# A change to a kernel

A Trainium2 kernel in raw Bass. Each change is traced through the code before it is run; then its result is given, and at the end why.

## The inputs

From the reference program:

~~~python
D_MODEL = 1024
BATCH = 1
SEQ = 1024
DEPTH = 1
DEC_BATCH = 8
DEC_SEQ = 1
PAST_LEN = 8192
PAGE_SIZE = 128
RWKV_HEAD_DIM = 64
RWKV_HEADS = D_MODEL // RWKV_HEAD_DIM
RWKV_WIDTH = RWKV_HEADS * RWKV_HEAD_DIM
LORA_DECAY = max(32, int(round(1.8 * D_MODEL ** 0.5 / 32)) * 32)
LORA_ICLR = max(32, int(round(1.8 * D_MODEL ** 0.5 / 32)) * 32)
LORA_VRES = max(32, int(round(1.3 * D_MODEL ** 0.5 / 32)) * 32)
RWKV_GN_EPS = 64e-5
GLA_HEADS = 4
GLA_KEY_WIDTH = D_MODEL // 2
GLA_VAL_WIDTH = D_MODEL
GLA_DK = GLA_KEY_WIDTH // GLA_HEADS
GLA_DV = GLA_VAL_WIDTH // GLA_HEADS
GLA_GATE_RANK = 16
GLA_GATE_NORMALIZER = 16.0
GLA_CHUNK = 64
GLA_NORM_EPS = 1e-5
FFN_HIDDEN = ((((8 * D_MODEL + 2) // 3) + 255) // 256) * 256
NORM_EPS = 1e-6
SHIFT_SIZES = (RWKV_WIDTH, RWKV_WIDTH, RWKV_WIDTH, LORA_DECAY, LORA_ICLR)
REST_SIZES = (GLA_KEY_WIDTH, GLA_KEY_WIDTH, GLA_VAL_WIDTH, GLA_GATE_RANK, D_MODEL, D_MODEL)
N_SHIFT = sum(SHIFT_SIZES)
def setup_inputs(seed: int = 0) -> dict:
    key = jax.random.key(seed)
    ks = iter(jax.random.split(key, 40))
    f32 = jnp.float32
    def nrm(shape, scale):
        return jax.random.normal(next(ks), shape, f32) * scale
    def unif(shape, lo, hi):
        return jax.random.uniform(next(ks), shape, f32, lo, hi)
    L, Lv, D = DEPTH, DEPTH - 1, D_MODEL
    return {
        'x_prompt': nrm((BATCH, SEQ, D), 1.0),
        'x_sample': nrm((DEC_BATCH, DEC_SEQ, D), 1.0),
        'state_shift': nrm((L, DEC_BATCH, D), 1.0),
        'state_wkv': nrm((L, DEC_BATCH, RWKV_HEADS, RWKV_HEAD_DIM, RWKV_HEAD_DIM), 0.05),
        'state_gla': nrm((L, DEC_BATCH, GLA_HEADS, GLA_DK, GLA_DV), 0.05),
        'norm_mix': 1.0 + nrm((L, D), 0.05),
        'w_in': nrm((L, D, N_IN), D ** -0.5),
        'mu_shift': unif((L, N_SHIFT), 0.0, 1.0),
        'rwkv_w0': unif((L, RWKV_WIDTH), -6.0, -1.0),
        'rwkv_w2': nrm((L, LORA_DECAY, RWKV_WIDTH), 0.5 * LORA_DECAY ** -0.5),
        'rwkv_a0': nrm((L, RWKV_WIDTH), 0.1),
        'rwkv_a2': nrm((L, LORA_ICLR, RWKV_WIDTH), 0.5 * LORA_ICLR ** -0.5),
        'rwkv_k_k': 0.85 + nrm((L, RWKV_WIDTH), 0.05),
        'rwkv_k_a': 1.0 + nrm((L, RWKV_WIDTH), 0.05),
        'rwkv_r_k': nrm((L, RWKV_HEADS, RWKV_HEAD_DIM), 0.1),
        'rwkv_lnx_g': 1.0 + nrm((L, RWKV_WIDTH), 0.05),
        'rwkv_lnx_b': nrm((L, RWKV_WIDTH), 0.01),
        'vres_w1': nrm((Lv, D, LORA_VRES), D ** -0.5),
        'vres_mu': unif((Lv, LORA_VRES), 0.0, 1.0),
        'vres_w2': nrm((Lv, LORA_VRES, RWKV_WIDTH), 0.5 * LORA_VRES ** -0.5),
        'vres_v0': nrm((Lv, RWKV_WIDTH), 0.1),
        'gla_a2': nrm((L, GLA_GATE_RANK, GLA_KEY_WIDTH), GLA_GATE_RANK ** -0.5),
        'gla_ab': nrm((L, GLA_KEY_WIDTH), 0.01),
        'gla_norm_g': 1.0 + nrm((L, GLA_DV), 0.05),
        'w_o': nrm((L, D, D), D ** -0.5),
        'norm_ffn': 1.0 + nrm((L, D), 0.05),
        'ffn_w_gu': nrm((L, D, 2 * FFN_HIDDEN), D ** -0.5),
        'ffn_w_down': nrm((L, FFN_HIDDEN, D), FFN_HIDDEN ** -0.5),
        'norm_final': 1.0 + nrm((D,), 0.05),
    }
def setup_inputs(seed=0):
    import zlib
    import numpy as np
    out = dict(_drawn_inputs(seed))
    spreads = {}
    factors = {'rwkv_lnx_b': 8.0, 'gla_ab': 8.0}
    for name, (base, spread) in spreads.items():
        noise = np.random.default_rng([zlib.crc32(name.encode()), seed]).standard_normal(out[name].shape)
        drawn = base * np.exp(spread * noise) if base else spread * noise
        out[name] = jnp.asarray(drawn.astype(out[name].dtype))
    for name, factor in factors.items():
        out[name] = (out[name] * factor).astype(out[name].dtype)
    return out
~~~

## The kernel

This version passes the check below. Parts that the changes do not touch are left out, as marked.

~~~python
from contextlib import ExitStack
# ... lines 2 to 7 stand in the diff
AX_X = mybir.AxisListType.X
P = 128
D = 1024
KT = D // P
T = 1024
NS = 8
TS = T + NS
XC = T + 2 * NS
HD = 64
NP = D // P
# ... lines 18 to 22 left out
VT = DV // P
CG = 128
NG = T // CG
F = 2816
FT = F // P
# ... lines 28 to 34 left out
TB = [(0, 344), (344, 344), (688, 344)]
PB = [(0, 342), (342, 342), (684, 340)]
LEVELS = [2, 4, 8, 16, 32]
C_ONES, C_BONES, C_ID, C_IDS, C_NIDS = 0, 128, 256, 384, 448
# ... lines 39 to 44 left out
C_DELTA = C_CAUSAL + 128
C_EPS = C_DELTA + NS
NCONST = C_EPS + 3
# ... lines 48 to 51 left out
W_LORA = 4096
WP = 4224
G_Q, G_K, G_V, G_B = 0, 1024, 2048, 4096
WG = 6144
# ... lines 56 to 61 stand in the diff
            return ctx.enter_context(nc.semaphore(name))
        def at(off, *dims):
            n = 1
            for d in dims:
                n *= d
            assert off + n <= 53200
            v = arena[:, off:off + n]
            if len(dims) == 1:
                return v
            names = "abcd"[:len(dims)]
            return v.rearrange("p (" + " ".join(names) + ") -> p " + " ".join(names),
                               **{names[j]: dims[j] for j in range(1, len(dims))})
        XN = at(0, KT, XC)
        MG = at(8320, KT, TS)
        WB = at(16576, WG)
        PAR = at(22720, NP, NPAR)
# ... lines 78 to 82 left out
        SMALL = 23960
        CON = at(24832, NCONST)
        ONES = CON[:, C_ONES:C_ONES + 128]
        BONES = CON[:, C_BONES:C_BONES + 128]
        IDF = CON[:, C_ID:C_ID + 128]
# ... lines 88 to 95 stand in the diff
        N_WLO = at(A0 + 3096, KT, 128)
        N_T0 = at(A0 + 4120, 1 + XC)
        N_WGLO = at(A0 + 5168, KT, 16)
        o = A0
# ... lines 100 to 129 left out
        o = A0
# ... lines 131 to 140 left out
        PPB = [at(aofs + 1024 * j, 8, 2 * CR) for j in range(2)]
        KE = at(take(T), T)
        ldofs = take(TS)
        LD = at(ldofs, TS)
# ... lines 145 to 150 stand in the diff
        GTB = [at(epofs, 8, 2 * CR), at(16576 + WP, 8, 2 * CR)]
        RK = at(take(TS), TS)
        TG = at(take(TS), TS)
        O = at(take(T), T)
# ... lines 155 to 169 left out
        assert max(gla_end, pair_end) <= 53200, (gla_end, pair_end)
        Q_R, Q_KP, Q_V, Q_KK, Q_KA, Q_W = range(6)
        SV = at(SMALL, 6, NP, NS)
        SB = at(SMALL + 384, NP, NS)
        STG = at(SMALL + 448, NP, NS)
# ... lines 175 to 200 stand in the diff
        x_loaded, con_loaded, par_loaded = sem("x_loaded"), sem("con_loaded"), sem("par_loaded")
        lo_w_loaded = sem("lo_w_loaded")
        done = [sem(f"bank{b}_done") for b in range(3)]
        out_of = [sem(f"bank{b}_evacuated") for b in range(3)]
        sq_ready, sq_used, rs_ready, xn_ready = sem("sq_ready"), sem("sq_used"), sem("rs_ready"), sem("xn_ready")
        v_step = sem("vector_step")
# ... lines 207 to 245 left out
        merged = sem("pair_merged")
        pairs_over = sem("pairs_over")
# ... lines 248 to 267 left out
        st_loaded = sem("sample_state_loaded")
        sv_done = sem("sample_values_transposed")
        sv_ready = sem("sample_values_ready")
        pool_step = sem("gpsimd_step")
        sa_step = sem("sample_vector_step")
        so_ready, so_done = sem("sample_out_ready"), sem("sample_out_transposed")
        osq_ready = sem("sample_root_ready")
# ... lines 275 to 292 stand in the diff
        J_GLA, PER_GLA = 3, 6
        J_PAIR, PER_PAIR = J_GLA + GH * PER_GLA, 10
        J_WO = J_PAIR + NP * PER_PAIR
        J_N2 = J_WO + KT + 1
        J_FFN = J_N2
        J_DOWN = J_FFN + 2 * FT
        J_N3 = J_DOWN + KT + 1
# ... lines 300 to 304 left out
        ends = {(job, b): slot(m) for m, (job, b, kt, n) in enumerate(PRODUCTS) if kt == n - 1}
# ... lines 306 to 311 left out
        def _(sp):
# ... lines 313 to 319 left out
            sp.dma_start(GAINS, gains[:, :, :]).then_inc(par_loaded, 16)
            sp.dma_start(MULO[:, 0:1], mu_lo[:, :]).then_inc(par_loaded, 16)
            sp.dma_start(GPAR, glapar[:, :]).then_inc(par_loaded, 16)
            with sp.Fori(0, GH) as h:
                sp.wait_ge(done[2], h * PER_GLA + (J_GLA - 1))
                sp.dma_start(WB, w_gla[h, :, :]).then_inc(gw_loaded, 16)
                sp.dma_start(GA2[0:16, :], w_gla2[h, :, :]).then_inc(gw_loaded, 16)
            sp.wait_ge(done[2], J_PAIR - 1)
            sp.dma_start(WB[:, 0:WP], w_pair[0, :, :]).then_inc(pw, 16)
# ... lines 329 to 364 stand in the diff
            sp.wait_ge(g_stored, 32 * GH)
            sp.wait_ge(s_stored, 16 * NP)
            sp.wait_ge(shift_stored, 16)
            sp.wait_ge(stored, 16 * (1 + KT))
        @block.gpsimd
        def _(pool):
            pool.wait_ge(xn_ready, KT)
            pool.dma_start(shT[:, :, :], XN[:, :, T - 1:TS]).then_inc(shift_stored, 16)
            with pool.Fori(0, GH) as h:
# ... lines 374 to 387 left out
            nc.gpsimd.tensor_tensor(S1, QQ[:, Q_V, :].unsqueeze(2).to_broadcast([P, HD, HD]),
                                    QQ[:, Q_KP, :].unsqueeze(1).to_broadcast([P, HD, HD]), ALU.mult).then_inc(pool_step, 1)
        @block.tensor
        def _(pe):
            def mm(out, lhsT, rhs, start, stop):
                return nc.tensor.matmul(out, lhsT, rhs, start=start, stop=stop)
            def gate(s, value):
                pe.wait_ge(s, value)
                pe.nop(nofuse=True)
# ... lines 397 to 417 left out
            with pe.Fori(0, GH) as h:
# ... lines 419 to 421 left out
                for b, (c0, n) in enumerate(XT):
                    gate(out_of[b], j0)
                    mm(bank[b][:, 0:n], GA2[0:16, :], GLO[0:16, c0:c0 + n], True, True).then_inc(done[b], 1)
# ... lines 425 to 459 left out
                for c in range(NG):
                    gate(g_sp, h * (NG + 1) + (c + 1))
                    mm(bank[4][:, 0:DV], KTM[:, c, :], VTM[:, c, :], True, True).then_inc(g_sps, 1)
# ... lines 463 to 470 left out
                mm(bank[3][0:NS, 0:P], GK_[:, T:TS], IDF, True, True).then_inc(g_kst, 1)
# ... lines 472 to 511 left out
            def chunk_step(i, c, stage):
# ... lines 513 to 519 left out
                if stage == 1:
# ... lines 521 to 523 left out
                    mm(bank[4][:, 0:HD], YB[c // 8][:, c % 8, :], RH, True, True).then_inc(u_done, 1)
# ... lines 525 to 537 left out
            def head_sums(src, blocks, before):
                for b, (c0, n) in enumerate(blocks):
                    gate(out_of[b], before)
                    mm(bank[b][:, 0:n], BONES, src[:, c0:c0 + n], True, True).then_inc(done[b], 1)
# ... lines 542 to 550 left out
            def chunk_products(i, previous):
# ... lines 552 to 589 left out
                for lv in range(len(LEVELS)):
# ... lines 591 to 608 left out
                    for hf in range(2):
# ... lines 610 to 619 left out
                        for c in range(8):
                            cc = 8 * hf + c
                            last = mm(bank[YBANK[hf]][:, c * CR:(c + 1) * CR], PPB[hf][:, c, :], Y[:, cc, :], True, True)
# ... lines 623 to 630 left out
            with pe.Fori(1, NP) as i:
                for s in range(SLOTS):
                    chunk_step(i - 1, s // 3, s % 3)
                    for m in range(len(PRODUCTS)):
                        if slot(m) == s:
                            projection(i, m)
# ... lines 637 to 662 stand in the diff
                    for b, (c0, n) in enumerate(TB):
                        if kt == 0:
                            pe.wait_ge(out_of[b], before)
                        last = mm(bank[b][:, 0:n], ONES, bufs[kt % 2][:, c0:c0 + n], kt == 0, kt == KT - 1)
                        if kt == KT - 1:
                            last.then_inc(done[b], 1)
# ... lines 669 to 693 stand in the diff
            def f(out, in_, func, bias=0.0, scale=1.0):
                return nc.scalar.activation(out, in_, func, bias=bias, scale=scale)
            for kt in range(KT):
                if kt == 0:
# ... lines 698 to 700 left out
                f(N_SQ[kt % 2], XN[:, kt, 0:TS], ACT.Square).then_inc(sq_ready, 1)
            act.wait_ge(con_loaded, 16)
            act.wait_ge(par_loaded, 16 * 5)
            for b, (c0, n) in enumerate(TB):
                act.wait_ge(done[b], J_NORM)
                f(N_RS[:, c0:c0 + n], bank[b][:, 0:n], ACT.Sqrt, EPS[0], 1.0 / D).then_inc(out_of[b], 1)
            for b, (c0, n) in enumerate(XB):
                act.wait_ge(done[b], J_LO)
                f(N_T0[:, 1 + c0:1 + c0 + n], bank[b][:, 0:n], ACT.Copy, scale=MULO[:, 0:1]).then_inc(mu_ready, 1)
            for b, (c0, n) in enumerate(XB):
                act.wait_ge(done[b], J_GLO)
                nc.scalar.copy(GLO[0:16, c0:c0 + n], bank[b][0:16, 0:n]).then_inc(out_of[b], 1)
            act.wait_ge(lo_ready, 1)
            f(LO[0:64, 0:TS], LO[0:64, 0:TS], ACT.Tanh).then_inc(a_step, 1)
            with act.Fori(0, GH) as h:
# ... lines 716 to 721 left out
                f(E0, E0, ACT.Exp, scale=-1.0).then_inc(a_step, 1)
                act.wait_ge(a_step, h + 2)
                f(E0, E0, ACT.Ln, bias=1.0).then_inc(g_ln, 1)
                for vt in range(VT):
                    for b, (c0, n) in enumerate(XT):
                        act.wait_ge(done[b], j0 + (2 + vt))
                        f(TGB[:, vt, c0:c0 + n], bank[b][:, 0:n], ACT.Tanh, scale=0.5).then_inc(out_of[b], 1)
                act.wait_ge(g_scan, h + 1)
                f(EPG, GB, ACT.Exp, scale=1.0 / GATE_NORM).then_inc(g_exp, 1)
                f(EMG, GB, ACT.Exp, scale=-1.0 / GATE_NORM).then_inc(g_exp, 1)
                f(GDM, GDE, ACT.Exp, scale=1.0 / GATE_NORM).then_inc(g_exp, 1)
                f(GAS, LA[:, T:TS], ACT.Exp, scale=1.0 / GATE_NORM).then_inc(g_exp, 1)
                for tt in range(9):
                    rows = P if tt < 8 else NS
                    act.wait_ge(g_vps, h * 9 + (tt + 1))
                    nc.scalar.copy(VTM[0:rows, tt, :], bank[3 + tt % 2][0:rows, 0:DV]).then_inc(g_v, 1)
                for q in range(2):
                    act.wait_ge(g_kt, h * 2 + (q + 1))
                    nc.scalar.copy(KTM[:, 4 * q:4 * q + 4, :].rearrange("p a b -> p (a b)"), bank[5][:, :]).then_inc(g_ktm, 1)
                for c in range(NG):
                    act.wait_ge(g_sp, h * (NG + 1) + (c + 1))
                    f(SF, SP[c % 2], ACT.Copy, scale=GF[:, c:c + 1]).then_inc(g_sf, 1)
# ... lines 744 to 747 left out
                nc.scalar.copy(GKS[0:NS, :], bank[3][0:NS, 0:P]).then_inc(g_ksm, 1)
                act.wait_ge(g_os, h + 1)
                nc.scalar.copy(OG[:, :, T:TS], bank[6][:, 0:VT * NS].rearrange("p (a b) -> p a b", b=NS)).then_inc(g_og, 1)
                act.wait_ge(g_og, h * (NG + 1) + NG + 1)
                f(GSQ, OG, ACT.Square).then_inc(g_sq, 1)
                for b, (c0, n) in enumerate(TB):
                    act.wait_ge(done[b], j0 + 6)
                    f(E0[:, c0:c0 + n], bank[b][:, 0:n], ACT.Sqrt, EPS[2], 1.0 / DV).then_inc(out_of[b], 1)
            def first_phase(i, s):
                j0 = base(i)
                def tanh(dst, job, b, bias):
                    c0, n = XT[b]
                    act.wait_ge(done[b], j0 + JOB[job])
                    f(dst[:, c0:c0 + n], bank[b][:, 0:n], ACT.Tanh, CUR[:, bias:bias + 1], 0.5).then_inc(out_of[b], 1)
                def mix(job, b, mu):
# ... lines 763 to 766 left out
                    f(T0[:, 1 + c0:1 + c0 + n], bank[b][:, 0:n], ACT.Copy, scale=CUR[:, mu:mu + 1]).then_inc(mu_ready, 1)
                def squares_of_k():
                    act.wait_ge(out_of[2], j0 + 3)
                    f(EM, K, ACT.Square, scale=CUR[:, P_KK:P_KK + 1]).then_inc(ksq, 1)
                def root(b):
                    c0, n = TB[b]
                    act.wait_ge(done[b], j0 + JOB["N"])
                    f(EM[:, c0:c0 + n], bank[b][:, 0:n], ACT.Sqrt).then_inc(out_of[b], 1)
                def decays():
                    act.wait_ge(ldr, i + 1)
                    f(EP[:, :, 1:65], B.rearrange("p (c t) -> p c t", t=CR), ACT.Exp).then_inc(ept, 1)
                    f(SV[:, Q_W, i, :], LD[:, T:TS], ACT.Exp).then_inc(ept, 1)
                def inverse_decays():
                    act.wait_ge(kk_ready, i + 1)
                    f(EM[:, 0:T], B, ACT.Exp, scale=-1.0).then_inc(ept, 1)
# ... lines 782 to 797 left out
            def chunk_side(i, s):
                c = s // 3
                if s % 3 == 0:
                    act.wait_ge(s_ready, i * (NC + 1) + (c + 1))
                    f(SD, SS[c % 2], ACT.Copy, scale=DC[:, c:c + 1]).then_inc(s_scaled, 1)
                if s % 3 == 2 and c % 8 == 7:
                    act.wait_ge(o_done, i * NC + (c + 1))
                    nc.scalar.copy(O[:, (c - 7) * CR:(c + 1) * CR], bank[6 + c // 8][:, :]).then_inc(o_ready, 1)
            def norm_square(i, job):
                act.wait_ge(out_of[2], job)
                f(EM[:, 0:T], O, ACT.Square).then_inc(var_sq, 1)
            def norm_root(i, job):
                for b, (c0, n) in enumerate(PB):
                    act.wait_ge(done[b], job)
                    f(EM[:, c0:c0 + n], bank[b][:, 0:n], ACT.Sqrt, EPS[1], 1.0 / HD).then_inc(out_of[b], 1)
            def second_phase(i, previous):
# ... lines 814 to 825 left out
                for lv in range(len(LEVELS) + 1):
                    for hf in range(2):
                        act.wait_ge(inv_yr, i * 11 + (1 if lv == 0 else 2 * lv + hf))
                        for e in range(2):
                            r = slice(64 * e, 64 * e + 64)
                            nc.scalar.copy(YB[hf][r, :, r], Y[r, 8 * hf:8 * hf + 8, :]).then_inc(inv_yb, 1)
                    for b, (c0, n) in enumerate(XT):
                        if lv != (3, 4, 4)[b]:
                            continue
                        if previous and b == 0:
                            act.wait_ge(merged, i)
                        act.wait_ge(done[b], job + 1)
                        f(TG[:, c0:c0 + n], bank[b][:, 0:n], ACT.Tanh, scale=0.5).then_inc(out_of[b], 1)
# ... lines 839 to 842 left out
            with act.Fori(1, NP) as i:
                act.wait_ge(p_start, i + 1)
                for s in range(SLOTS):
                    chunk_side(i - 1, s)
                    first_phase(i, s)
                first_phase(i, SLOTS)
# ... lines 849 to 885 stand in the diff
            steps = [0]
            def step(ins):
                ins.then_inc(v_step, 1)
                steps[0] += 1
                dve.wait_ge(v_step, steps[0])
            def loop_step(i, per):
# ... lines 892 to 896 left out
                def end(passes):
                    assert n[0] == per, n[0]
# ... lines 899 to 917 left out
            def shift(dst, t0, rest, ready, job):
                for b, (c0, n) in enumerate(XB):
                    dve.wait_ge(mu_ready, ready(b))
                    m = min(n, T - c0)
                    ins = V_.scalar_tensor_tensor(dst[:, c0:c0 + m], bank[b][:, 0:m], rest, t0[:, c0:c0 + m],
                                                  ALU.mult, ALU.add)
                    if b == 2:
                        ins = V_.scalar_tensor_tensor(dst[:, T:TS], bank[b][:, T - c0:TS - c0], rest,
# ... lines 926 to 934 left out
            with dve.Fori(0, GH) as h:
# ... lines 936 to 949 left out
                V_.tensor_tensor(B3, B3, each(GDE, CG), ALU.subtract).then_inc(g_scan, 1)
# ... lines 951 to 954 left out
                for b, (c0, n) in enumerate(XT):
                    dve.wait_ge(done[b], j0 + 4)
                    m = min(n, T - c0)
                    ins = V_.tensor_tensor(GK_[:, c0:c0 + m], bank[b][:, 0:m], EMG[:, c0:c0 + m], ALU.mult)
# ... lines 959 to 961 left out
                for b, (c0, n) in enumerate(XT):
                    dve.wait_ge(done[b], j0 + 5)
                    m = min(n, T - c0)
                    ins = V_.scalar_tensor_tensor(GQ_[:, c0:c0 + m], bank[b][:, 0:m], DK ** -0.5, EPG[:, c0:c0 + m],
# ... lines 966 to 1005 left out
            def first_phase(i, s, st):
# ... lines 1007 to 1018 left out
                def shift_block(dst, job, b, rest):
# ... lines 1020 to 1022 left out
                    ins = V_.scalar_tensor_tensor(dst[:, c0:c0 + m], bank[b][:, 0:m], par1(rest), T0[:, c0:c0 + m],
                                                  ALU.mult, ALU.add)
                    if b == 2:
                        ins = V_.scalar_tensor_tensor(dst[:, T:TS], bank[b][:, T - c0:TS - c0], par1(rest),
# ... lines 1027 to 1085 left out
            def merge(i, job, part, st):
# ... lines 1087 to 1094 left out
                if part == 4:
# ... lines 1096 to 1098 left out
                    V_.tensor_tensor(MG[:, i, 0:T], MG[:, i, 0:T], O, ALU.add).then_inc(merged, 1)
            def second_phase(i, previous, st):
# ... lines 1101 to 1128 left out
                V_.tensor_tensor(X_, over(IDS, NC), X_, ALU.subtract).then_inc(inv_xr, 1)
                V_.tensor_tensor(Y, over(IDS, NC), Y, ALU.subtract).then_inc(inv_yr, 1)
                for lv in range(len(LEVELS)):
# ... lines 1132 to 1142 left out
                    for hf in range(2):
                        cs = slice(8 * hf, 8 * hf + 8)
                        if lv < len(LEVELS) - 1:
                            dve.wait_ge(inv_xd, i * 8 + (2 * lv + hf + 1))
                            V_.tensor_tensor(X_[:, cs, :], X_[:, cs, :],
                                             bank[5 + hf][:, :].rearrange("p (c t) -> p c t", t=CR),
                                             ALU.subtract).then_inc(inv_xr, 1)
                        dve.wait_ge(inv_yd, i * 10 + (2 * lv + hf + 1))
                        V_.tensor_tensor(Y[:, cs, :], Y[:, cs, :],
                                         bank[YBANK[hf]][:, :].rearrange("p (c t) -> p c t", t=CR),
                                         ALU.subtract).then_inc(inv_yr, 1)
# ... lines 1154 to 1169 left out
            for s in range(SLOTS + 1):
                first_phase(0, s, step)
            second_phase(0, False, step)
            with dve.Fori(1, NP) as i:
# ... lines 1174 to 1180 left out
                end(NP - 1)
            for s in range(SLOTS):
                chunk_side(NP - 1, s)
            centre(NP - 1, J_WO - 1, step)
            for part in range(5):
                merge(NP - 1, J_WO, part, step)
# ... lines 1187 to 1192 stand in the diff
                return QQ[:, q, :]
            step(V_.tensor_tensor(S2, S0, over(vec(Q_KK), HD), ALU.mult))
            step(V_.tensor_reduce(SA, S2, AX_X, ALU.add))
            step(V_.tensor_tensor(S2, each(SA, HD), over(vec(Q_KA), HD), ALU.mult))
            step(V_.tensor_tensor(S0, S0, over(vec(Q_W), HD), ALU.mult))
            step(V_.tensor_tensor(S0, S0, S2, ALU.subtract))
            dve.wait_ge(pool_step, 1)
            V_.tensor_tensor(S0, S0, S1, ALU.add).then_inc(state_new, 1)
            dve.wait_ge(state_new, 1)
            step(V_.tensor_tensor(S2, S0, over(vec(Q_R), HD), ALU.mult))
            step(V_.tensor_reduce(OO, S2, AX_X, ALU.add))
            step(V_.tensor_reduce(ST[:, 0:1], OO, AX_X, ALU.add))
            step(V_.tensor_scalar(ST[:, 1:2], ST[:, 0:1], 1.0 / HD, None, ALU.mult))
            step(V_.tensor_scalar(OO, OO, ST[:, 1:2], None, ALU.subtract))
            step(V_.tensor_tensor(OSQ, OO, OO, ALU.mult))
            V_.tensor_reduce(ST[:, 3:4], OSQ, AX_X, ALU.add).then_inc(sa_step, 1)
            dve.wait_ge(osq_ready, 1)
            step(V_.reciprocal(ST[:, 5:6], ST[:, 4:5]))
            for e in range(2):
                V_.tensor_scalar(O2[0:64, e * HD:(e + 1) * HD], OO[64 * e:64 * e + 64, :],
                                 ST[64 * e:64 * e + 64, 5:6], None, ALU.mult).then_inc(so_ready, 1)
            dve.wait_ge(a_step, 2 + GH)
            step(V_.tensor_tensor(SO, SO, each(PAR[:, :, P_LNG], NS), ALU.mult))
            step(V_.tensor_tensor(SO, SO, each(PAR[:, :, P_LNB], NS), ALU.add))
# ... lines 1217 to 1248 stand in the diff
def constants():
    import numpy as np
    c = np.zeros((P, NCONST), np.float32)
    t = np.arange(P) % HD
    j = np.arange(CR)
    eye = np.eye(HD, dtype=np.float32)
    c[:, C_ONES:C_ONES + 128] = 1
    c[:, C_BONES:C_BONES + 128] = np.arange(P)[:, None] // HD == np.arange(P)[None] // HD
    c[:, C_ID:C_ID + 128] = np.eye(P)
# ... lines 1258 to 1262 left out
    head = (np.arange(P)[:, None] // HD == np.arange(P)[None] // HD)
# ... lines 1264 to 1269 left out
    for n, m in enumerate(LEVELS):
        off = (t[:, None] // (2 * m) == j[None] // (2 * m)) & (t[:, None] // m > j[None] // m)
# ... lines 1272 to 1315 left out
        "w_o": np.stack([tiles(a["w_o"][0], m * 128, 128) for m in range(KT)]),
        "w_gu": np.stack([np.concatenate([tiles(wgu, f * 128, 128), tiles(wgu, F + f * 128, 128)], 1)
                          for f in range(FT)]),
        "w_d": np.stack([tiles(wd, m * 128, 128) for m in range(KT)]),
# ... lines 1320 to 1337 left out
~~~

## The check

Each version is built for the chip and then run in the instruction-level simulator with its race detector on. The run must end, and the outputs must be finite and agree with the reference within bounds. A version can fail by a data race, a semaphore race, a deadlock, NaN or inf, wrong values, a read of memory that it has not written, or a refusal by the build. The simulator fills memory that was never written with NaN and refuses most reads of bytes that still belong to an earlier tile.

## Change 1, to the kernel above

~~~diff
--- before.py
+++ after.py
@@ -2,6 +2,7 @@
 import concourse.bass as bass
 from concourse import mybir
 F32 = mybir.dt.float32
+F32R = mybir.dt.float32r
 I32 = mybir.dt.int32
 ACT = mybir.ActivationFunctionType
 ALU = mybir.AluOpType
@@ -56,6 +57,22 @@
 def hybrid_step(nc, xT, prevT, gains, consts, w_lo, w_glo, mu_lo, w_gla, w_gla2, glapar, w_pair, par,
                 gla_s, wkv_s, w_o, w_gu, w_d, yT, shT, wkvp, glap, wkvs, glas):
     with ExitStack() as ctx:
+        def rounded(name, off, n):
+            with ExitStack() as below:
+                if off:
+                    below.enter_context(nc.sbuf_tensor(name + "_below", [P, off], F32))
+                return below.enter_context(nc.sbuf_tensor(name, [P, n], F32R))
+        A0 = 24832 + NCONST + 3 * KT
+        A0 += -A0 % 8
+        WOUT, WFFN = A0 + 8264, 24832 + C_BONES
+        MGHR = [rounded(f"merged_high{kt}", kt * TS, TS) for kt in range(KT)]
+        MGLR = [rounded(f"merged_low{kt}", 8320 + kt * TS, TS) for kt in range(KT)]
+        WOHR = [rounded(f"wo_high{j}", WOUT + 1024 * j, D) for j in range(2)]
+        WOLR = [rounded(f"wo_low{j}", WOUT + 2048 + 1024 * j, D) for j in range(2)]
+        XHR = MGHR
+        XLR = [rounded(f"x_low{kt}", 8256 + kt * TS, TS) for kt in range(KT)]
+        WGHR = [rounded(f"gate_up_high{q}", WFFN + 2048 * q, D) for q in range(2)]
+        WGLR = [rounded(f"gate_up_low{q}", WFFN + 2048 * q + 1024, D) for q in range(2)]
         arena = ctx.enter_context(nc.sbuf_tensor("arena", [P, 53200], F32))
         bank = [ctx.enter_context(nc.psum_tensor(f"bank{n}", [P, 512], F32)) for n in range(8)]
         def sem(name):
@@ -88,8 +105,6 @@
         IDS = CON[:, C_IDS:C_IDS + 64]
         NIDS = CON[:, C_NIDS:C_NIDS + 64]
         GAINS = at(24832 + NCONST, 3, KT)
-        A0 = 24832 + NCONST + 3 * KT
-        A0 += -A0 % 8
         EPS = [CON[:, C_EPS + j:C_EPS + j + 1] for j in range(3)]
         N_SQ = [at(A0 + 1032 * j, TS) for j in range(2)]
         N_RS = at(A0 + 2064, TS)
@@ -145,6 +160,7 @@
         B = at(ldofs, T)
         PP = at(ldofs, NC, CR)
         KP = at(take(TS), TS)
+        KP_END = o
         EM = at(take(TS), TS)
         epofs = take(NC * 65)
         EP = at(epofs, NC, 65)
@@ -175,26 +191,36 @@
         SO = at(SMALL + 512, NP, NS)
         SM_END = SMALL + 576
         assert SM_END <= 24832
-        s_ = A0
-        S0 = at(s_, HD, HD)
-        S1 = at(s_ + 4096, HD, HD)
-        S2 = at(s_ + 8192, HD, HD)
-        QQ = at(s_ + 12288, 6, HD)
-        SA = at(s_ + 12672, HD)
-        OO = at(s_ + 12736, HD)
-        ST = at(s_ + 12800, 8)
-        O2 = at(s_ + 12808, 2 * HD)
-        OSQ = at(s_ + 12936, HD)
-        XN2 = at(0, KT, TS)
+        S0 = at(16576, HD, HD)
+        S1 = at(A0 + 4096, HD, HD)
+        S2 = at(A0, HD, HD)
+        s_ = 16576 + 4096
+        QQ = at(s_, 6, HD)
+        SA = at(s_ + 384, HD)
+        OO = at(s_ + 448, HD)
+        ST = at(s_ + 512, 8)
+        O2 = at(s_ + 520, 2 * HD)
+        OSQ = at(s_ + 648, HD)
+        assert s_ + 712 <= 22720 and KP_END >= A0 + 8192
+        MGH = at(0, KT, TS)
+        assert KP_END == WOUT
+        f_ = WOUT
+        WOH = [at(f_ + 1024 * j, KT, 128) for j in range(2)]
+        WOL = [at(f_ + 2048 + 1024 * j, KT, 128) for j in range(2)]
+        F_SQ = [at(f_ + 4096 + 1032 * j, TS) for j in range(2)]
+        F_RS = at(f_ + 6160, TS)
+        XH = at(0, KT, TS)
+        XL = at(8256, KT, TS)
         H = at(16576, KT, TS)
-        f_ = A0
-        WO = [at(f_ + 1024 * j, KT, 128) for j in range(2)]
-        F_SQ = [at(f_ + 2048 + 1032 * j, TS) for j in range(2)]
-        F_RS = at(8320 + 6912, TS)
-        WGU = [at(8320 + 2048 * j, 2, KT, 128) for j in range(2)]
+        w_ = WFFN
+        WGH = [at(w_ + 2048 * j, KT, 128) for j in range(2)]
+        WGL = [at(w_ + 2048 * j + 1024, KT, 128) for j in range(2)]
+        assert C_BONES + 4096 <= C_EPS and C_ONES + 128 <= C_BONES
         f0 = A0
         ACTV = at(f0, FT, TS)
         assert f0 + FT * TS <= 53200, f0
+        KH = FT // 2
+        WD0 = [at(w_ + 2048 * j, KH, 128) for j in range(2)]
         WD = [at(8320 + 4096, FT, 128), at(8320, FT, 128)]
         Y_SQ = [at(1032 * j, TS) for j in range(2)]
         Y_RS = at(2064, TS)
@@ -275,18 +301,15 @@
         mg_ready = sem("merged_ready")
         h_loaded = sem("h_loaded")
         wo_loaded = [sem(f"wo_loaded{j}") for j in range(2)]
-        wo_used = sem("wo_used")
-        h_ready = sem("h_ready")
-        sq2, sq2_used, rs2 = sem("ffn_square_ready"), sem("ffn_square_used"), sem("ffn_root_ready")
-        xn2_ready = sem("ffn_input_ready")
+        mg_hi, mg_lo = sem("merged_high_ready"), sem("merged_low_ready")
+        wo_hi, wo_lo = sem("wo_high_ready"), sem("wo_low_ready")
+        sq2, sq2_used = sem("ffn_square_ready"), sem("ffn_square_used")
+        xn2_ready, x_hi, x_lo = sem("ffn_input_ready"), sem("ffn_input_high_ready"), sem("ffn_input_low_ready")
         gu_loaded = [sem(f"gate_up_loaded{j}") for j in range(2)]
-        gu_used = sem("gate_up_used")
-        silu_ready = sem("silu_ready")
-        act_ready = sem("activations_ready")
+        gu_hi, gu_lo = sem("gate_up_high_ready"), sem("gate_up_low_ready")
+        wd0_loaded = [sem(f"first_down_loaded{j}") for j in range(2)]
         wd_loaded = [sem(f"down_loaded{j}") for j in range(2)]
-        wd_used = sem("down_used")
-        y_ready = sem("h_final_ready")
-        sq3, sq3_used, rs3 = sem("final_square_ready"), sem("final_square_used"), sem("final_root_ready")
+        sq3, sq3_used = sem("final_square_ready"), sem("final_square_used")
         yn_ready = sem("y_ready")
         stored, shift_stored = sem("stored"), sem("shift_stored")
         J_NORM, J_LO, J_GLO = 1, 2, 3
@@ -329,36 +352,37 @@
             with sp.Fori(1, NP) as i:
                 sp.wait_ge(done[2], i * PER_PAIR + (J_PAIR - 3))
                 sp.dma_start(WB[:, 0:WP], w_pair[i, :, :]).then_inc(pw, 16)
+            sp.wait_ge(done[2], J_WO - 3)
+            sp.dma_start(S0.rearrange("p a b -> p (a b)"), wkv_s[:, :]).then_inc(st_loaded, 16)
             sp.wait_ge(pairs_over, 1)
-            sp.dma_start(S0.rearrange("p a b -> p (a b)"), wkv_s[:, :]).then_inc(st_loaded, 16)
+            for m in range(2):
+                sp.dma_start(WOL[m], w_o[m, :, :].rearrange("p (k n) -> p k n", n=128)).then_inc(wo_loaded[m], 16)
             sp.wait_ge(state_new, 1)
             sp.dma_start(wkvs[:, :], S0.rearrange("p a b -> p (a b)")).then_inc(stored, 16)
             sp.wait_ge(mg_ready, 1)
-            for m in range(2):
-                sp.dma_start(WO[m], w_o[m, :, :].rearrange("p (k n) -> p k n", n=128)).then_inc(wo_loaded[m], 16)
+            sp.wait_ge(stored, 16)
             for kt in range(KT):
                 sp.dma_start(H[:, kt, :], xT[kt, :, :]).then_inc(h_loaded, 16)
+            for q in range(2):
+                sp.dma_start(WGL[q].rearrange("p k n -> p (k n)"), w_gu[0, :, q * D:(q + 1) * D]).then_inc(gu_loaded[q], 16)
             with sp.Fori(0, KT // 2 - 1) as g:
                 for j in range(2):
                     sp.wait_ge(done[2], g * 2 + (J_WO + 1 + j))
-                    sp.dma_start(WO[j], w_o[g * 2 + (2 + j), :, :].rearrange("p (k n) -> p k n", n=128)
+                    sp.dma_start(WOL[j], w_o[g * 2 + (2 + j), :, :].rearrange("p (k n) -> p k n", n=128)
                                  ).then_inc(wo_loaded[j], 16)
-            sp.wait_ge(done[2], J_WO + KT)
+            with sp.Fori(1, FT) as ft:
+                for q in range(2):
+                    sp.wait_ge(done[2], ft * 2 + (J_FFN - 1 + q))
+                    sp.dma_start(WGL[q].rearrange("p k n -> p (k n)"), w_gu[ft, :, q * D:(q + 1) * D]
+                                 ).then_inc(gu_loaded[q], 16)
             for j in range(2):
-                sp.dma_start(WGU[j].rearrange("p a k n -> p (a k n)"), w_gu[j, :, :]).then_inc(gu_loaded[j], 16)
-            with sp.Fori(0, FT // 2 - 1) as g:
-                for j in range(2):
-                    sp.wait_ge(done[2], g * 4 + (J_FFN + 2 + 2 * j))
-                    sp.dma_start(WGU[j].rearrange("p a k n -> p (a k n)"), w_gu[g * 2 + (2 + j), :, :]
-                                 ).then_inc(gu_loaded[j], 16)
-            sp.dma_start(WD[0].rearrange("p k n -> p (k n)"), w_d[0, :, :]).then_inc(wd_loaded[0], 16)
-            sp.wait_ge(done[2], J_DOWN)
-            sp.dma_start(WD[1].rearrange("p k n -> p (k n)"), w_d[1, :, :]).then_inc(wd_loaded[1], 16)
-            with sp.Fori(0, KT // 2 - 1) as g:
-                for j in range(2):
-                    sp.wait_ge(done[2], g * 2 + (J_DOWN + 1 + j))
-                    sp.dma_start(WD[j].rearrange("p k n -> p (k n)"), w_d[g * 2 + (2 + j), :, :]
-                                 ).then_inc(wd_loaded[j], 16)
+                sp.wait_ge(done[2], J_DOWN - 1 + j)
+                sp.dma_start(WD0[j].rearrange("p k n -> p (k n)"), w_d[0, :, j * KH * P:(j + 1) * KH * P]
+                             ).then_inc(wd0_loaded[j], 16)
+            for m in range(1, KT):
+                if m > 2:
+                    sp.wait_ge(done[2], J_DOWN + m - 1)
+                sp.dma_start(WD[m % 2].rearrange("p k n -> p (k n)"), w_d[m, :, :]).then_inc(wd_loaded[m % 2], 16)
             for kt in range(KT):
                 sp.wait_ge(yn_ready, kt + 1)
                 sp.dma_start(yT[kt, :, :], H[:, kt, :]).then_inc(stored, 16)
@@ -637,26 +661,31 @@
                 chunk_products(i, True)
             for s in range(SLOTS):
                 chunk_step(NP - 1, s // 3, s % 3)
+            for g in range(3):
+                last = nc.tensor.transpose(bank[3][:, g * P:(g + 1) * P],
+                                           SV[:, 2 * g:2 * g + 2, :, :].rearrange("p a b c -> p (a b c)"), IDF)
+            last.then_inc(sv_done, 1)
             pe.wait_ge(o_ready, 2 * NP)
             head_sums(O, PB, J_WO - 2)
             pe.wait_ge(var_sq, NP)
             head_sums(EM[:, 0:T], PB, J_WO - 1)
-            pe.wait_ge(pairs_over, 1)
-            for g in range(3):
-                last = nc.tensor.transpose(bank[3][:, g * P:(g + 1) * P],
-                                           SV[:, 2 * g:2 * g + 2, :, :].rearrange("p a b c -> p (a b c)"), IDF)
-            last.then_inc(sv_done, 1)
             pe.wait_ge(so_ready, 2)
             mm(bank[4][:, 0:64], O2[0:64, :], CON[0:64, C_ID:C_ID + 64], True, True).then_inc(so_done, 1)
-            pe.wait_ge(mg_ready, 1)
+            def split_products(b, n, wh, wl, xh, xl, c0):
+                for kt in range(KT):
+                    hi = wh[:, kt * P:kt * P + P]
+                    xs = [x[kt][:, c0:c0 + n] for x in (xh, xl)]
+                    mm(bank[b][:, 0:n], hi, xs[0], kt == 0, False)
+                    mm(bank[b][:, 0:n], hi, xs[1], False, False)
+                    last = mm(bank[b][:, 0:n], wl[:, kt * P:kt * P + P], xs[0], False, kt == KT - 1)
+                last.then_inc(done[b], 1)
+            pe.wait_ge(mg_lo, 2 * KT)
             with pe.Fori(0, KT // 2) as g:
                 for j in range(2):
-                    gate(wo_loaded[j], g * 16 + 16)
+                    gate(wo_lo, g * 2 + (j + 1))
                     for b, (c0, n) in enumerate(TB):
                         gate(out_of[b], g * 2 + (J_WO + j))
-                        for kt in range(KT):
-                            last = mm(bank[b][:, 0:n], WO[j][:, kt, :], MG[:, kt, c0:c0 + n], kt == 0, kt == KT - 1)
-                        last.then_inc(done[b], 1)
+                        split_products(b, n, WOHR[j], WOLR[j], MGHR, MGLR, c0)
             def mean_square(sq, used, bufs, before):
                 for kt in range(KT):
                     pe.wait_ge(sq, kt + 1)
@@ -669,25 +698,34 @@
                         elif b == 2:
                             last.then_inc(used, 1)
             mean_square(sq2, sq2_used, F_SQ, J_N2 - 1)
-            pe.wait_ge(xn2_ready, KT)
-            with pe.Fori(0, FT // 2) as g:
-                for j in range(2):
-                    gate(gu_loaded[j], g * 16 + 16)
-                    for q in range(2):
-                        for b, (c0, n) in enumerate(TB):
-                            gate(out_of[b], g * 4 + (J_FFN + 2 * j + q))
-                            for kt in range(KT):
-                                last = mm(bank[b][:, 0:n],
-                                          WGU[j][:, q, kt, :], XN2[:, kt, c0:c0 + n], kt == 0, kt == KT - 1)
-                            last.then_inc(done[b], 1)
-            with pe.Fori(0, KT // 2) as g:
-                for j in range(2):
-                    gate(wd_loaded[j], g * 16 + 16)
+            pe.wait_ge(x_lo, KT)
+            with pe.Fori(0, FT) as ft:
+                for q in range(2):
+                    gate(gu_lo, ft * 2 + (q + 1))
                     for b, (c0, n) in enumerate(TB):
-                        gate(out_of[b], g * 2 + (J_DOWN + j))
-                        for kt in range(FT):
-                            last = mm(bank[b][:, 0:n], WD[j][:, kt, :], ACTV[:, kt, c0:c0 + n], kt == 0, kt == FT - 1)
+                        gate(out_of[b], ft * 2 + (J_FFN + q))
+                        split_products(b, n, WGHR[q], WGLR[q], XHR, XLR, c0)
+            for j in range(2):
+                pe.wait_ge(wd0_loaded[j], 16)
+                for b, (c0, n) in enumerate(TB):
+                    if j == 0:
+                        pe.wait_ge(out_of[b], J_DOWN)
+                    for kt in range(KH):
+                        last = mm(bank[b][:, 0:n], WD0[j][:, kt, :], ACTV[:, j * KH + kt, c0:c0 + n],
+                                  j + kt == 0, j == 1 and kt == KH - 1)
+                    if j == 1:
                         last.then_inc(done[b], 1)
+            def down(m, odd, loads):
+                gate(wd_loaded[odd], loads)
+                for b, (c0, n) in enumerate(TB):
+                    gate(out_of[b], m + J_DOWN)
+                    for kt in range(FT):
+                        last = mm(bank[b][:, 0:n], WD[odd][:, kt, :], ACTV[:, kt, c0:c0 + n], kt == 0, kt == FT - 1)
+                    last.then_inc(done[b], 1)
+            with pe.Fori(0, KT // 2 - 1) as g:
+                down(g * 2 + 1, 1, g * 16 + 16)
+                down(g * 2 + 2, 0, g * 16 + 16)
+            down(KT - 1, 1, 16 * (KT // 2))
             mean_square(sq3, sq3_used, Y_SQ, J_N3 - 1)
         @block.scalar
         def _(act):
@@ -849,37 +887,67 @@
                 second_phase(i, True)
             for s in range(SLOTS):
                 chunk_side(NP - 1, s)
-            norm_square(NP, J_WO - 1)
-            norm_root(NP, J_WO)
             act.wait_ge(sv_done, 1)
             for g in range(3):
                 for q in range(2):
                     for e in range(2):
                         nc.scalar.copy(QQ[64 * e:64 * e + 64, 2 * g + q, :],
                                        bank[3][64 * q:64 * q + 64, g * P + 64 * e:g * P + 64 * e + 64]).then_inc(sv_ready, 1)
+            norm_square(NP, J_WO - 1)
+            norm_root(NP, J_WO)
+            act.wait_ge(merged, NP)
+            for kt in range(KT):
+                nc.scalar.copy(MGHR[kt][:, 0:T], MG[:, kt, 0:T]).then_inc(mg_hi, 1)
             act.wait_ge(sa_step, 1)
             f(ST[:, 4:5], ST[:, 3:4], ACT.Sqrt, EPS[1], 1.0 / HD).then_inc(osq_ready, 1)
             act.wait_ge(so_done, 1)
             nc.scalar.copy(SO.rearrange("p a b -> p (a b)"), bank[4][:, 0:64]).then_inc(a_step, 1)
-            def squares(bufs, ready, used, job):
-                for kt in range(KT):
-                    act.wait_ge(out_of[2], job + kt + 1)
-                    if kt >= 2:
-                        act.wait_ge(used, kt - 1)
-                    f(bufs[kt % 2], H[:, kt, :], ACT.Square).then_inc(ready, 1)
-            def roots(dst, job):
+            def wo_high(m):
+                act.wait_ge(wo_loaded[m % 2], 16 * (m // 2 + 1))
+                nc.scalar.copy(WOHR[m % 2][:, :], WOL[m % 2].rearrange("p k n -> p (k n)")).then_inc(wo_hi, 1)
+            wo_high(0)
+            wo_high(1)
+            act.wait_ge(mg_ready, 1)
+            for kt in range(KT):
+                nc.scalar.copy(MGHR[kt][:, T:TS], MG[:, kt, T:TS]).then_inc(mg_hi, 1)
+            def squares(bufs, ready, used, job, kt):
+                act.wait_ge(out_of[2], job + kt + 1)
+                if kt >= 2:
+                    act.wait_ge(used, kt - 1)
+                f(bufs[kt % 2], H[:, kt, :], ACT.Square).then_inc(ready, 1)
+            def inverse_roots(dst, job):
                 for b, (c0, n) in enumerate(TB):
                     act.wait_ge(done[b], job)
-                    f(dst[:, c0:c0 + n], bank[b][:, 0:n], ACT.Sqrt, EPS[0], 1.0 / D).then_inc(out_of[b], 1)
-            squares(F_SQ, sq2, sq2_used, J_WO)
-            roots(F_RS, J_N2)
-            with act.Fori(0, FT) as ft:
+                    f(dst[:, c0:c0 + n], bank[b][:, 0:n], ACT.Ln, EPS[0], 1.0 / D).then_inc(out_of[b], 1)
+                for b, (c0, n) in enumerate(TB):
+                    act.wait_ge(out_of[b], job)
+                    f(dst[:, c0:c0 + n], dst[:, c0:c0 + n], ACT.Exp, scale=-0.5).then_inc(rs_ready, 1)
+            for kt in range(KT):
+                if kt + 2 < KT:
+                    wo_high(kt + 2)
+                squares(F_SQ, sq2, sq2_used, J_WO, kt)
+            inverse_roots(F_RS, J_N2)
+            def gate_up_high(ft, q):
+                act.wait_ge(gu_loaded[q], ft * 16 + 16)
+                nc.scalar.copy(WGHR[q][:, :], WGL[q].rearrange("p k n -> p (k n)")).then_inc(gu_hi, 1)
+            def silu(ft):
                 for b, (c0, n) in enumerate(TB):
                     act.wait_ge(done[b], ft * 2 + (J_FFN + 1))
                     f(ACTV[:, ft, c0:c0 + n], bank[b][:, 0:n], ACT.Silu).then_inc(out_of[b], 1)
+            gate_up_high(0, 0)
+            for kt in range(KT):
+                act.wait_ge(xn2_ready, kt + 1)
+                nc.scalar.copy(XHR[kt][:, :], XL[:, kt, :]).then_inc(x_hi, 1)
+            with act.Fori(0, FT - 1) as ft:
+                gate_up_high(ft, 1)
+                silu(ft)
+                gate_up_high(ft + 1, 0)
+            gate_up_high(FT - 1, 1)
+            silu(FT - 1)
             act.wait_ge(done[2], J_DOWN)
-            squares(Y_SQ, sq3, sq3_used, J_DOWN)
-            roots(Y_RS, J_N3)
+            for kt in range(KT):
+                squares(Y_SQ, sq3, sq3_used, J_DOWN, kt)
+            inverse_roots(Y_RS, J_N3)
         @block.vector
         def _(dve):
             V_ = nc.vector
@@ -1187,6 +1255,10 @@
             dve.wait_ge(s_stored, 16 * NP)
             dve.wait_ge(merged, NP)
             V_.memset(ST, 0.0).then_inc(pairs_over, 1)
+            for kt in range(KT):
+                dve.wait_ge(mg_hi, kt + 1)
+                V_.tensor_tensor(MGLR[kt][:, 0:T], MG[:, kt, 0:T], MGHR[kt][:, 0:T].bitcast(F32),
+                                 ALU.subtract).then_inc(mg_lo, 1)
             dve.wait_ge(sv_ready, 12)
             dve.wait_ge(st_loaded, 16)
             def vec(q):
@@ -1217,32 +1289,50 @@
             step(V_.tensor_tensor(SO, SO, SB, ALU.add))
             step(V_.scalar_tensor_tensor(SO, STG, 1.0, SO, ALU.add, ALU.mult))
             V_.tensor_tensor(MG[:, :, T:TS], MG[:, :, T:TS], SO, ALU.add).then_inc(mg_ready, 1)
+            for kt in range(KT):
+                dve.wait_ge(mg_hi, KT + kt + 1)
+                V_.tensor_tensor(MGLR[kt][:, T:TS], MG[:, kt, T:TS], MGHR[kt][:, T:TS].bitcast(F32), ALU.subtract).then_inc(mg_lo, 1)
+            def wo_low(m):
+                dve.wait_ge(wo_hi, m + 1)
+                V_.tensor_tensor(WOLR[m % 2][:, :], WOL[m % 2].rearrange("p k n -> p (k n)"), WOHR[m % 2][:, :].bitcast(F32), ALU.subtract).then_inc(wo_lo, 1)
+            wo_low(0)
             dve.wait_ge(h_loaded, 16 * KT)
-            with dve.Fori(0, KT) as m:
+            for m in range(KT):
+                if m + 1 < KT:
+                    wo_low(m + 1)
                 for b, (c0, n) in enumerate(TB):
                     dve.wait_ge(done[b], m + (J_WO + 1))
                     V_.scalar_tensor_tensor(H[:, m, c0:c0 + n], bank[b][:, 0:n], 0.5, H[:, m, c0:c0 + n],
                                             ALU.mult, ALU.add).then_inc(out_of[b], 1)
-            for b in range(3):
-                dve.wait_ge(out_of[b], J_N2)
-            step(V_.reciprocal(F_RS, F_RS))
-            for kt in range(KT):
-                V_.scalar_tensor_tensor(XN2[:, kt, :], H[:, kt, :], GAINS[:, 1, kt:kt + 1], F_RS,
-                                        ALU.mult, ALU.mult).then_inc(xn2_ready, 1)
-            with dve.Fori(0, FT) as ft:
+            def gate_up_low(job, q):
+                dve.wait_ge(gu_hi, job + 1)
+                V_.tensor_tensor(WGLR[q][:, :], WGL[q].rearrange("p k n -> p (k n)"), WGHR[q][:, :].bitcast(F32), ALU.subtract).then_inc(gu_lo, 1)
+            def up(ft):
                 for b, (c0, n) in enumerate(TB):
                     dve.wait_ge(out_of[b], ft * 2 + (J_FFN + 1))
                     dve.wait_ge(done[b], ft * 2 + (J_FFN + 2))
                     V_.tensor_tensor(ACTV[:, ft, c0:c0 + n], bank[b][:, 0:n], ACTV[:, ft, c0:c0 + n],
                                      ALU.mult).then_inc(out_of[b], 1)
+            dve.wait_ge(rs_ready, 3)
+            for kt in range(KT):
+                V_.scalar_tensor_tensor(XL[:, kt, :], H[:, kt, :], GAINS[:, 1, kt:kt + 1], F_RS,
+                                        ALU.mult, ALU.mult).then_inc(xn2_ready, 1)
+            for kt in range(KT):
+                dve.wait_ge(x_hi, kt + 1)
+                V_.tensor_tensor(XLR[kt][:, :], XL[:, kt, :], XHR[kt][:, :].bitcast(F32), ALU.subtract).then_inc(x_lo, 1)
+            gate_up_low(0, 0)
+            with dve.Fori(0, FT - 1) as ft:
+                gate_up_low(ft * 2 + 1, 1)
+                gate_up_low(ft * 2 + 2, 0)
+                up(ft)
+            gate_up_low(2 * FT - 1, 1)
+            up(FT - 1)
             with dve.Fori(0, KT) as m:
                 for b, (c0, n) in enumerate(TB):
                     dve.wait_ge(done[b], m + (J_DOWN + 1))
                     V_.tensor_tensor(H[:, m, c0:c0 + n], bank[b][:, 0:n], H[:, m, c0:c0 + n],
                                      ALU.add).then_inc(out_of[b], 1)
-            for b in range(3):
-                dve.wait_ge(out_of[b], J_N3)
-            step(V_.reciprocal(Y_RS, Y_RS))
+            dve.wait_ge(rs_ready, 6)
             for kt in range(KT):
                 V_.scalar_tensor_tensor(H[:, kt, :], H[:, kt, :], GAINS[:, 2, kt:kt + 1], Y_RS,
                                         ALU.mult, ALU.mult).then_inc(yn_ready, 1)
~~~

### Trace

1. The hunks in order.
 - `F32R` is added.
 - `rounded(...)` lays float32r tensors over the arena: `MGHR`, `MGLR`, `WOHR`, `WOLR`, `XLR`, `WGHR`, `WGLR`. `A0` moves up.
 - `KP_END` is recorded.
 - The sample buffers S0, QQ, SA, OO, ST, O2, OSQ move to 16576 onward, and S2 moves to A0. WOL, F_SQ, F_RS, XL, WGL and WD0 get new places.
 - Semaphores `mg_hi`, `mg_lo`, `wo_hi`, `wo_lo`, `x_hi`, `x_lo`, `gu_hi`, `gu_lo` and `wd0_loaded` come in; several `used` and `ready` ones go.
 - SP: earlier S0 load, new weight loads.
 - PE: earlier sample transposes in bank 3, three-term products, a split first down product.
 - ACT: high copies, `squares` taken one kt at a time, `inverse_roots`.
 - DVE: low parts, `wo_low`, `gate_up_low`, no reciprocals.

2. Do the overlaid tensors sit on the arena bytes meant? `MGHR[kt]` starts at kt*1032 floats, or kt*4128 bytes, a multiple of 32. `MGLR[kt]` starts at 8320 + kt*1032, exactly on `MG[:, kt, :]`. WOUT = A0 + 8264 with A0 a multiple of 8 gives 32-byte multiples. The highest arena byte stays 53200*4 = 212800, against about 208 KiB. The offsets agree if the arena starts where the `_below` tensors start, as the nested allocation intends.

3. Is the in-place low part safe? ACT copies `MG[:, kt, 0:T]` to `MGHR[kt]` and increments `mg_hi`. DVE waits for `mg_hi` kt+1 and then writes `MG - MGHR` over MG. The 8 sample columns follow after `mg_ready`, with `mg_hi` KT+kt+1 = 9..16. PE waits for `mg_lo` 2*KT = 16. Every byte is written under its float32r name before the matmul, so this closes.

4. Does S0 at 16576..20672 land on weights still read? `sp.wait_ge(done[2], J_WO - 3)` is the pair-loop wait `i * PER_PAIR + (J_PAIR - 3)` with i = 8, since J_PAIR + 80 = J_WO. It marks the last projection of pair 7. The Trainium skill (TensorE) states that matmuls complete in program order, so banks 0 and 1 are finished too. QQ at 20672..21056 overlaps WB's tail and `GTB[1]`; ACT writes it after `sv_done`, which follows all chunk steps on PE.

5. The transposes lost `pe.wait_ge(pairs_over, 1)`. Whether bank 3 still has a reader from the last chunk step depends on lines left out (513 to 537). No fault can be shown there from the printed lines. Likewise, any wait on `shift_stored` before ACT overwrites XN through MGHR would lie in lines left out.

6. Now the W_O phase by hand. PE's loop for m = g*2 + j has `gate(wo_lo, g * 2 + (j + 1))`, so product m needs `wo_lo` ≥ m+1. DVE's `wo_low(m)` needs `wo_hi` ≥ m+1. ACT's `wo_high(m)` makes that increment after `wo_loaded[m % 2]` reaches 16*(m//2+1). SP loads weight m ≥ 2 after `done[2]` ≥ J_WO + m - 1, that is, after product m-2.

7. The first trips. ACT runs `wo_high(0)` and `wo_high(1)`, so `wo_hi` = 2. DVE runs `wo_low(0)`, later `wo_low(1)`. PE does m = 0, `done[2]` = J_WO+1, and SP loads weight 2. ACT at kt=0 does `wo_high(2)` (`wo_hi` = 3), then `squares(..., 0)` after `out_of[2]` ≥ J_WO+1, which DVE gives at m=0. ACT at kt=1 does `wo_high(3)` (`wo_hi` = 4) and `squares(..., 1)`. These trips advance.

8. The middle trip, kt=2. ACT does `wo_high(4)`, making `wo_hi` = 5. It then calls `squares` with kt=2: `out_of[2]` ≥ J_WO+3 is reached after DVE's m=2, and next comes `if kt >= 2: act.wait_ge(used, kt - 1)`, that is, `sq2_used` ≥ 1. Who increments `sq2_used`? Only `last.then_inc(used, 1)` in PE's `mean_square(sq2, sq2_used, F_SQ, J_N2 - 1)`, issued after the whole `pe.Fori(0, KT // 2)` loop.

9. Can PE leave that loop while ACT stands at kt=2? With `wo_hi` = 5, DVE can finish `wo_low(4)`, giving `wo_lo` = 5, and PE can run m = 0..4. At m = 5 (g=2, j=1) PE needs `wo_lo` ≥ 6. DVE's `wo_low(5)` needs `wo_hi` ≥ 6, and that increment is `wo_high(5)`, which ACT issues at kt=3 after the blocked `squares` of kt=2. The cycle is ACT on `sq2_used` 1, PE on `wo_lo` 6, DVE on `wo_hi` 6.

10. Does anything break the cycle? ACT's stream is in order, and `wo_high(kt + 2)` precedes only the squares of its own kt, so the lead is two tiles. The old code had no ACT work inside the weight path: PE took `wo_loaded` directly and could finish all eight products while ACT waited on `sq2_used`. `F_SQ` still has two buffers, so the wait applies from kt=2. All the lines of this cycle are printed, and no timing changes the counts.

11. The remaining places, briefly. In the FFN, ACT's `gate_up_high(ft, 1)` then `silu(ft)`, with DVE's `gate_up_low(ft*2+1, 1)`, gives PE `gu_lo` 2*ft+2 before `up(ft)` is due, and SP's wait J_FFN - 1 + 2*ft + q follows the product that read the old weights. That chain advances. WFFN spans 24960..29056, over constants whose last readers precede `mg_ready`, and EPS stays clear by the assert. The final norm's `squares` has no weight work between its trips, so its `sq3_used` wait is met by PE.
   `rs_ready` is counted to 3 and 6; the printed lines show no other increment.

12. Ranking. The open points of step 5 rest on unseen lines and are only possible. The three-engine wait cycle of steps 8 and 9 is certain on every schedule and stops the run in the output projection, before any output of the FFN. The forecast is a hang: five output-projection tiles complete, and the sixth never starts.

Verdict before the run: it deadlocks (chance of passing: 3 in 100).

### Result

The version deadlocked.

~~~text
DeadlockException: Deadlock detected!
simulate(): machine quiescent with 19 timeline(s) still parked — deadlock:
  core 0 I-3206: parked on SemWait { wait: SyncWait { sync_type: semaphore, id: 201, ant_name: Some("wo_low_ready"), wait_mode: sem_ge_reg, wait_value: None, wait_reg: Some("PE_tmp_3203") }, receive_overhead_ns: 12 }
  core 0 I-4512: parked on SemWait { wait: SyncWait { sync_type: semaphore, id: 203, ant_name: Some("ffn_square_used"), wait_mode: sem_ge_imm, wait_value: Some(1), wait_reg: None }, receive_overhead_ns: 8 }
  core 0 I-5974: parked on SemWait { wait: SyncWait { sync_type: semaphore, id: 200, ant_name: Some("wo_high_ready"), wait_mode: sem_ge_imm, wait_value: Some(6), wait_reg: None }, receive_overhead_ns: 7 }
[cut]
~~~

## Trying a fix

Steps 8 and 9 found it: ACT's `ffn_square_used` 1, DVE's `wo_high_ready` 6 and PE's register wait on `wo_low_ready`, which they put at 6. The message is cut after three of 19 timelines. ACT must supply every high weight part before any square that waits for `mean_square`.

~~~diff
--- before.py
+++ after.py
@@ -926,4 +926,5 @@
                 if kt + 2 < KT:
                     wo_high(kt + 2)
+            for kt in range(KT):
                 squares(F_SQ, sq2, sq2_used, J_WO, kt)
             inverse_roots(F_RS, J_N2)
~~~

`wo_high(m)` now needs only product m-2 through SP's load, and no product needs a square. All eight products finish, then `mean_square` supplies `sq2_used`. No count or buffer changes. The FFN, the split first down product and `inverse_roots` have not run yet: their printed counts and offsets close by hand, but a hidden race, a left-out increment of `rs_ready` or a tolerance miss could remain. Passing is more likely than not. Chance of passing: 84 in 100.

The patched version passed the check.

The pass confirms that moving the squares behind all the high weight copies cures the deadlock, with the later phases also passing this check; the patched version was not run on a chip. It gives up part of an overlap: squares 0 and 1 need no `used` wait, yet now stand behind `wo_high(7)` and so behind product 5. The final norm has no weight copies between its squares and needs no mending.

## Why change 1 failed

The rule comes from the code: each engine's stream stops at an unmet wait, so work placed behind it cannot release that wait. What protected the kernel before the change was that SP alone raised the `wo_loaded` on which PE gated, so no product needed anything that ACT issued behind its `used` wait. The semaphore cycle depends on no timing, so a chip would hang too (not run).

The trace in hindsight. Steps 8 and 9 decided it, and their numbers hold when recounted. The five complete tiles of step 12 are PE's products only: DVE parks in `wo_low(5)` ahead of its m=4 addition, so four tiles reach `H`. Step 5, on bank 3 and `shift_stored`, rested on left-out lines. The patched version keeps the earlier transposes without `pairs_over` and shows no fault under this check; that says nothing about a chip. It likewise keeps the `rs_ready` counts of step 11. Step 2 rested on nested allocation placing the overlays on the arena; the failing message does not test it, and the patched version's right values support it.

To carry over. When an engine's in-order stream gains a production step for another engine's loop, check that no wait between two such steps needs a signal which that other engine sends only after the loop; count how many items the producer is ahead at that wait.
